# A change to a kernel

A Trainium2 kernel in Tile for eight cores. Each change is traced through the code before it is run; then its result is given, and at the end why.

## The inputs

From the reference program:

~~~python
D_MODEL = 1024
BATCH = 1
SEQ = 2048
DEPTH = 1
MEM_LEN = 256
ATT_WIDTH = D_MODEL // 2
HEAD_DIM = 64
N_ATT_HEADS = ATT_WIDTH // HEAD_DIM
CONV_WIDTH = D_MODEL - ATT_WIDTH
CONV_K = 3
DILATED_PATTERNS = ((128, 1), (512, 4), (2048, 16))
N_MEM_HEADS = 4
MEM_HEAD_DIM = D_MODEL // N_MEM_HEADS
D_FF = 4 * D_MODEL
NORM_EPS = 1e-6
NEG_INF = -1e30
IN_COLS = 3 * ATT_WIDTH + 3 * CONV_WIDTH
kernel_name = "hybrid_dilated_attn_shortconv_block"
_drawn_inputs = setup_float32
def setup_float32(seed: int = 0) -> dict:
    key = jax.random.key(0)
    ks = jax.random.split(key, 17)
    f32 = jnp.float32
    def dense(k, fan_in, shape, gain=1.0):
        return jax.random.normal(k, shape, f32) * (gain * fan_in ** -0.5)
    def gain(k, n):
        return 1.0 + 0.02 * jax.random.normal(k, (n,), f32)
    return {
        "x": jax.random.normal(ks[0], (BATCH, SEQ, D_MODEL), f32),
        "mem": jax.random.normal(ks[1], (BATCH, MEM_LEN, D_MODEL), f32),
        "g_mix": gain(ks[2], D_MODEL),
        "w_in": dense(ks[3], D_MODEL, (D_MODEL, IN_COLS)),
        "conv_w": dense(ks[4], CONV_K, (CONV_K, CONV_WIDTH)),
        "g_attn_out": gain(ks[5], ATT_WIDTH),
        "g_conv_out": gain(ks[6], CONV_WIDTH),
        "w_out": dense(ks[7], D_MODEL, (D_MODEL, D_MODEL), 0.5),
        "g_xattn": gain(ks[8], D_MODEL),
        "g_mem": gain(ks[9], D_MODEL),
        "w_q_mem": dense(ks[10], D_MODEL, (D_MODEL, D_MODEL)),
        "w_kv_mem": dense(ks[11], D_MODEL, (D_MODEL, 2 * D_MODEL)),
        "w_o_mem": dense(ks[12], D_MODEL, (D_MODEL, D_MODEL), 0.5),
        "g_mlp": gain(ks[13], D_MODEL),
        "w_up": dense(ks[14], D_MODEL, (D_MODEL, D_FF)),
        "w_down": dense(ks[15], D_FF, (D_FF, D_MODEL), 0.5),
        "g_final": gain(ks[16], D_MODEL),
    }
def setup_float32(seed=0):
    import zlib
    import numpy as np
    out = dict(_drawn_inputs(seed))
    spreads = {}
    factors = {'g_mix': 3.424,
     'g_attn_out': 8.0,
     'g_conv_out': 8.0,
     'g_xattn': 8.0,
     'g_mem': 8.0,
     'g_mlp': 4.941,
     'g_final': 2.866}
    for name, (base, spread) in spreads.items():
        noise = np.random.default_rng([zlib.crc32(name.encode()), seed]).standard_normal(out[name].shape)
        drawn = base * np.exp(spread * noise) if base else spread * noise
        out[name] = __import__('jax').numpy.asarray(drawn.astype(out[name].dtype))
    for name, factor in factors.items():
        out[name] = (out[name] * factor).astype(out[name].dtype)
    return out
def setup_inputs():
    return {k: jnp.asarray(v).astype(jnp.bfloat16) for k, v in setup_float32(0).items()}
~~~

## The kernel

This version passes the check below. Parts that the changes do not touch are left out, as marked.

~~~python
import concourse.bass as bass
from concourse import mybir
from concourse.libnrt import PhysicalAddress
from concourse.replica_groups import get_dma_mask_from_physical, logical_to_physical_core_id
bf = mybir.dt.bfloat16
f32 = mybir.dt.float32
hf = mybir.dt.float16
PRE = 1.0 / 16
LN16 = 2.772588722239781
LN8 = 2.0794415416798357
A = mybir.ActivationFunctionType
Op = mybir.AluOpType
AX = mybir.AxisListType
CORES = ("core_a", "core_b", "hbm")
GROUPS = [list(range(8))]
EPS = 1e-6
NEG = -1e30
BIG = 3e38
KB = 1024
def to_root(tc, cc, sem, gall, t, src):
    for arm in tc.SwitchCoreId([mybir.EngineType.Pool], n=256):
        rank = arm.logical % 8
# ... lines 23 to 33 left out
        if rank == 0:
            cc.wait_inc(sem, total, acquire=[gall[:, t]])
def input_shard_spec():
    return {"x": (None, CORES, None), "w_kv_mem": (None, CORES)}
def kernel(tc, ins, outs):
    nc = tc.nc
    V, S, G, T = nc.vector, nc.scalar, nc.gpsimd, nc.tensor
    with (
# ... lines 42 to 47 left out
        tc.tile_pool(name="dr", bufs=1, space=bass.MemoryType.DRAM) as dr,
    ):
        def mmt(shape=(128, 512), dt=f32):
            return pm.tile(list(shape), dt, name="mm", tag="mm")
        def att(shape=(128, 512), dt=f32):
            return pa.tile(list(shape), dt, name="oo", tag="oo")
        def cvt(shape=(128, 512), dt=f32):
            return pc.tile(list(shape), dt, name="cv", tag="cv")
        def gate(dma, inst):
            tc.add_manual_dep(dma.ins, inst.ins.name,
                              mybir.DependencyInfo(mybir.DependencyClass.Sync, mybir.DependencyReason.DATA),
                              reason="pace")
        S.preload_act_table_set("natural_log_exp_and_others")
        xn = [el.tile([128, 1024], bf, name=f"xn{t}", offset=t * 2 * KB) for t in range(2)]
        gmx = sb.tile([8, 128], bf, name="gmx")
        gst = sb.tile([40, 128], bf, name="gst")
        ga = sb.tile([128, 4], bf, name="ga")
        nc.sync.dma_start(out=gmx[:], in_=ins["g_mix"].rearrange("(a b) -> a b", b=128))
        for t in range(2):
            nc.sync.dma_start(out=xn[t][:], in_=ins["x"][0, t * 128:(t + 1) * 128, :])
        def load_win(g, deps=(None, None)):
            w = wp.tile([128, 8, 512], bf, name=f"win{g}", offset=g * 8 * KB)
            for h in range(2):
                d = nc.sync.dma_start(out=w[:, h * 4:(h + 1) * 4, :],
                                      in_=ins["w_in"].rearrange("(k p) n -> p k n", p=128)[:, h * 4:(h + 1) * 4, g * 512:(g + 1) * 512])
                if deps[h] is not None:
                    gate(d, deps[h])
            return w
        win = [load_win(g) for g in range(3)]
        mn = [el.tile([128, 1024], bf, name=f"mn{t}", offset=(4 + t * 2) * KB) for t in range(2)]
        for t in range(2):
            nc.sync.dma_start(out=mn[t][:], in_=ins["mem"][0, t * 128:(t + 1) * 128, :])
        wkv = wp.tile([128, 8, 256], bf, name="wkv", offset=108 * KB)
# ... lines 81 to 87 left out
        ident = sb.tile([128, 128], bf, name="ident")
        G.memset(ident[:], 0.0)
        G.affine_select(out=ident[:], in_=ident[:], pattern=[[-1, 128]], compare_op=Op.not_equal,
                        fill=1.0, base=0, channel_multiplier=1)
        ones = sb.tile([128, 128], bf, name="ones")
        V.memset(ones[:], 1.0)
        wrm = sb.tile([128, 512], bf, name="wrm")
        V.memset(wrm[:], 0.0)
        epsc = sb.tile([128, 1], f32, name="epsc")
        V.memset(epsc[:], EPS)
        ln16 = sb.tile([128, 3], f32, name="ln16")
# ... lines 99 to 101 left out
        identh = sb.tile([128, 128], hf, name="identh")
# ... lines 103 to 106 left out
        mb = sb.tile([128, 256], f32, name="mb")
        G.memset(mb[:], 0.0)
        G.affine_select(out=mb[:, 0:128], in_=mb[:, 0:128], pattern=[[1, 128]],
                        compare_op=Op.is_ge, fill=NEG, base=0, channel_multiplier=-1)
        G.affine_select(out=mb[:, 128:256], in_=mb[:, 128:256], pattern=[[-1, 128]],
                        compare_op=Op.is_ge, fill=NEG, base=0, channel_multiplier=1)
        mb3 = sb.tile([128, 4, 128], bf, name="mb3")
        G.memset(mb3[:], 0.0)
        G.affine_select(out=mb3[:], in_=mb3[:], pattern=[[0, 4], [-1, 128]],
                        compare_op=Op.is_ge, fill=NEG, base=0, channel_multiplier=1)
        em = sb.tile([128, 2, 256], bf, name="em")
        G.memset(em[:], BIG)
        G.affine_select(out=em[:, :, 0:128], in_=em[:, :, 0:128], pattern=[[0, 2], [1, 128]],
                        compare_op=Op.is_ge, fill=0.0, base=0, channel_multiplier=-1)
        G.affine_select(out=em[:, :, 128:256], in_=em[:, :, 128:256], pattern=[[0, 2], [-1, 128]],
                        compare_op=Op.is_ge, fill=0.0, base=0, channel_multiplier=1)
        um = sb.tile([128, 4], bf, name="um")
        G.memset(um[:], 1.0)
        G.affine_select(out=um[:], in_=um[:], pattern=[[-32, 4]], compare_op=Op.is_ge, fill=0.0,
                        base=0, channel_multiplier=1)
        G.affine_select(out=um[:], in_=um[:], pattern=[[32, 4]], compare_op=Op.is_ge, fill=0.0,
                        base=31, channel_multiplier=-1)
        bm = sb.tile([128, 32], bf, name="bm")
        with nc.allow_low_precision("exact 0/1 sums"):
            V.tensor_reduce(out=bm[:], in_=ident[:].rearrange("p (u v) -> p v u", u=4), axis=AX.X, op=Op.add)
        hs = sb.tile([8, 128], bf, name="hs")
        G.memset(hs[:], 1.0)
        G.affine_select(out=hs[:], in_=hs[:], pattern=[[1, 128]], compare_op=Op.is_ge, fill=0.0,
                        base=0, channel_multiplier=-16)
        G.affine_select(out=hs[:], in_=hs[:], pattern=[[-1, 128]], compare_op=Op.is_ge, fill=0.0,
                        base=15, channel_multiplier=16)
        hm = sb.tile([128, 8, 2], f32, name="hm")
        V.memset(hm[:], 1.0)
        V.memset(hm[:, 0:1, :], 0.0)
        qa = wp.tile([68, 2048], hf, name="qa", offset=48 * KB)
        ka = wp.tile([68, 2048], hf, name="ka", offset=52 * KB)
        vT = wp.tile([64, 2048], hf, name="vT", offset=56 * KB)
        osr = wp.tile([65, 2048], hf, name="osr", offset=60 * KB)
        va = wp.tile([128, 3, 16, 65], hf, name="va", offset=112 * KB)
        kvall = wp.tile([128, 8, 2, 256], hf, name="kvall", offset=119 * KB)
        R4 = qa[64:68, :].rearrange("p (n u j) -> p n u j", n=4, u=4)
        dg = sb.tile([128, 4, 128], hf, name="dg")
        V.memset(dg[64:68], 1.0)
        G.affine_select(out=dg[64:68], in_=dg[64:68], pattern=[[1, 4], [0, 128]], compare_op=Op.is_equal,
                        fill=0.0, base=0, channel_multiplier=-1)
        V.memset(ka[64:68, :], 1.0)
        V.memset(va[:, :, :, 64:65], 1.0)
        gT = sb.tile([128, 48], f32, name="gT")
        tg = cvt((128, 1024), bf)
        T.transpose(tg[:, 0:8], gmx[:], ident[0:8, 0:8])
        V.tensor_scalar(gT[:, 0:8], tg[:, 0:8], PRE, None, op0=Op.mult)
        g_mix, g_xat, g_mlp, g_mem, g_cvo = (gT[:, 0:8], gT[:, 8:16], gT[:, 16:24], gT[:, 24:32], gT[:, 32:36])
        cw = gT[:, 36:48].rearrange("p (t c) -> p t c", t=3)
        def gb(g, a, b, n):
            return g[:, a:b].unsqueeze(2).to_broadcast([128, b - a, n])
        def bc(r, n):
            return r.unsqueeze(1).to_broadcast([r.shape[0], n, r.shape[1]])
        def rstd(name, sqt, nch, d, shape=256, pre=False, tag="rst"):
            ps = cvt()
            for k in range(nch):
                T.matmul(ps[:, 0:shape], ones[:], sqt[:, k, :], start=(k == 0), stop=(k == nch - 1))
            r = sb.tile([128, shape], f32, name=name, tag=tag, bufs=2 if tag == "rst" else 1)
            S.activation(r[:], ps[:, 0:shape], A.Ln, bias=epsc[:], scale=1.0 / d)
            if pre == 2:
                rq = sb.tile([128, shape], f32, name=name + "q")
                S.activation(rq[:], r[:], A.Exp, scale=-0.5, bias=ln16[:, 1:2])
                S.activation(r[:], r[:], A.Exp, scale=-0.5, bias=ln16[:, 0:1])
                return r, rq
            if pre:
                S.activation(r[:], r[:], A.Exp, scale=-0.5, bias=ln16[:, 0:1])
            else:
                S.activation(r[:], r[:], A.Exp, scale=-0.5)
            return r
        xg = sb.tile([128, 8, 258], hf, name="xg", tag="t1")
        sq = sb.tile([128, 8, 256], bf, name="sq", tag="t2")
        xT = sb.tile([128, 8, 256], bf, name="xT", tag="t4")
        for j in range(2):
            tp = mmt((128, 4, 256), bf)
            for kk in range(4):
                for t in range(2):
                    k = 4 * j + kk
                    T.transpose(tp[:, kk, t * 128:(t + 1) * 128], xn[t][:, k * 128:(k + 1) * 128], ident[:])
            V.tensor_tensor(xg[:, 4 * j:4 * j + 4, 2:258], tp[:], gb(g_mix, 4 * j, 4 * j + 4, 256), op=Op.mult)
            S.activation(sq[:, 4 * j:4 * j + 4, :], tp[:], A.Square)
            S.activation(xT[:, 4 * j:4 * j + 4, :], tp[:], A.Copy)
        r1, r1q = rstd("r1", sq, 8, 1024, pre=2, tag="r1")
        hx = sb.tile([128, 8, 2], hf, name="hx")
        V.tensor_tensor(hx[:], xg[:, :, 256:258], bc(r1[:, 254:256], 8), op=Op.mult)
        hall = sb.tile([128, 8, 8, 2], hf, name="hall")
        col1 = tc.collective(replica_groups=GROUPS, shared_outs=[hall[:], qa[:], ka[:], vT[:], kvall[:]], sems=5)
        cc = col1.__enter__()
        inc = cc.remote_dma_broadcast_einops(hall[:], hx[:], remote_sem=cc.sems[3], repeat="R p k t -> S p R k t")
        dsts, evs = [qa, ka, vT], []
        for g in range(3):
            sr = el.tile([128, 4, 256], hf, name=f"src{g}", offset=(8 + g * 2) * KB)
            ps = [mmt((128, 2, 256)) for _ in range(2)]
            for k in range(8):
                wv = win[g][:, k, :].rearrange("p (m c) -> p c m", c=4)
                for c in range(4):
                    T.matmul(ps[c // 2][:, c % 2, :], wv[:, c, :], xg[:, k, 2:258],
                             start=(k == 0 and c % 2 == 0), stop=(k == 7 and c % 2 == 1), skip_group_check=True)
            for j in range(2):
                ev = V.tensor_tensor(sr[:, 2 * j:2 * j + 2, :], ps[j][:], bc((r1q if g == 0 else r1)[:], 2), op=Op.mult)
            evs.append(ev)
            cc.remote_dma_broadcast_einops(
                dsts[g][0:64, :].rearrange("p (r t) -> p r t", r=8), sr[:],
                remote_sem=cc.sems[g], rearrange="R (S j) c t -> S (c j) R t")
        cc.wait_inc(cc.sems[3], inc, acquire=[hall[:]])
        for g in range(3):
            cc.wait_inc(cc.sems[g], inc, acquire=[dsts[g][:]])
        w_cg = load_win(4, (evs[1], None))
        w_xc = load_win(5, (evs[2], None))
        w_bg = load_win(3)
        wout = wp.tile([128, 8, 1024], bf, name="wout", offset=64 * KB)
        nc.sync.dma_start(out=wout[:, 4:8, :],
                          in_=ins["w_out"][512:1024].rearrange("(c p) n -> p c n", p=128))
        nc.sync.dma_start(out=wout[:, 0:4, :],
                          in_=ins["w_out"][0:512].rearrange("(m c) n -> m c n", c=4))
        wqm = wp.tile([128, 8, 1024], bf, name="wqm", offset=80 * KB)
        wom = wp.tile([128, 8, 1024], bf, name="wom", offset=96 * KB)
        for w, nm_ in ((wqm, "w_q_mem"), (wom, "w_o_mem")):
            for h in range(4):
                nc.sync.dma_start(out=w[:, 2 * h:2 * h + 2, :],
                                  in_=ins[nm_].rearrange("(k p) n -> p k n", p=128)[:, 2 * h:2 * h + 2, :])
        T.transpose(tg[:, 64:104], gst[:], ident[0:40, 0:40])
        V.tensor_copy(gT[:, 8:48], tg[:, 64:104])
        V.tensor_scalar(gT[:, 8:24], gT[:, 8:24], PRE, None, op0=Op.mult)
        memT = sb.tile([128, 8, 256], hf, name="memT", tag="t5")
        msq = sb.tile([128, 8, 256], bf, name="msq", tag="t2")
# ... lines 236 to 244 left out
        pkv = cvt((128, 2, 256))
        for a in range(2):
            for k in range(8):
                T.matmul(pkv[:, a, :], wkv[:, k, a * 128:(a + 1) * 128], memT[:, k, :], start=(k == 0), stop=(k == 7))
        kvs = sb.tile([128, 2, 256], hf, name="kvs")
        V.tensor_tensor(kvs[:], pkv[:], bc(rm[:], 2), op=Op.mult)
        inc = cc.remote_dma_broadcast_einops(kvall[:], kvs[:], remote_sem=cc.sems[4], repeat="R p a m -> S p R a m")
        cc.wait_inc(cc.sems[4], inc, acquire=[kvall[:]])
        col1.__exit__(None, None, None)
        q1 = qa[:].rearrange("d (n p) -> d n p", n=16)
        k1 = ka[:].rearrange("d (n p) -> d n p", n=16)
        v1 = vT[:].rearrange("d (n p) -> d n p", n=16)
# ... lines 257 to 259 left out
        q3 = qa[:].rearrange("d (p r) -> d r p", r=16)
        k3 = ka[:].rearrange("d (p r) -> d r p", r=16)
        v3 = vT[:].rearrange("d (p r) -> d r p", r=16)
        emf = em[:].rearrange("p a b -> p (a b)")
        mx3 = sb.tile([128, 16], f32, name="mx3")
# ... lines 265 to 271 left out
        nmx3 = sb.tile([128, 16], hf, name="nmx3")
        V.tensor_scalar(nmx3[:], mx3[:], -1.0, None, op0=Op.mult)
        idv = identh[:].rearrange("p (n u s) -> p n s u", n=4, s=8)
        def maxpass(n):
            mx = sb.tile([128, 8], f32, name="mx", tag="mx", bufs=2)
            jk = el.tile([128, 256], f32, name="mjk", offset=15 * KB)
            for g in range(4):
                ps = mmt((128, 2, 256))
                for i in range(2):
                    if g < 2:
                        b = 4 * n + 2 * g + i
                        q, c, p = q1[0:64, b, :], k1[0:64, b, :], k1[0:64, b - 1:b + 1, :]
                        lone = b == 0
                    else:
                        r = 2 * (g - 2) + i
                        q, c, p = q2[0:64, r, n, :], k2[0:64, r, n, :], k2[0:64, r, n - 1:n + 1, :]
                        lone = n == 0
                    if lone:
                        T.matmul(ps[:, i, 128:256], q, c, start=True, stop=True)
                        V.tensor_tensor_reduce(jk[:, 0:128], ps[:, i, 128:256], mb[:, 128:256], 1.0, NEG, Op.add, Op.max,
                                               mx[:, 2 * g + i:2 * g + i + 1])
                    else:
                        T.matmul(ps[:, i, :], q, p, start=True, stop=True)
                        V.tensor_tensor_reduce(jk[:], ps[:, i, :], mb[:], 1.0, NEG, Op.add, Op.max,
                                               mx[:, 2 * g + i:2 * g + i + 1])
            nmx = sb.tile([128, 8], hf, name="nmx", tag="nmx", bufs=2)
            V.tensor_scalar(nmx[:], mx[:], -1.0, None, op0=Op.mult)
            am = sb.tile([128, 4, 4], hf, name="am", tag="am", bufs=2)
            V.tensor_tensor(am[:], nmx[:, 4:8].unsqueeze(2).to_broadcast([128, 4, 4]),
                            um[:].unsqueeze(1).to_broadcast([128, 4, 4]), op=Op.mult)
            pt = att()
            T.matmul(pt[64:68, 0:128], nmx[:, 0:4], identh[:], start=True, stop=True)
            for r in range(4):
                T.matmul(pt[64:68, 128:256].rearrange("p (v r) -> p r v", r=4)[:, r, :], am[:, r, :], bm[:],
                         start=True, stop=True)
            for s in range(8):
                T.matmul(pt[64:68, 256 + s * 16:256 + (s + 1) * 16], idv[:, n, s, :], nmx3[:], start=True, stop=True)
            nm = sb.tile([128, 128], hf, name="nm", tag="nm", bufs=2)
            V.tensor_reduce(out=nm[64:68, :], in_=pt[64:68, 0:384].rearrange("p (a j) -> p j a", a=3), axis=AX.X, op=Op.min)
            V.tensor_tensor(R4[:, n], dg[64:68], bc(nm[64:68, :], 4), op=Op.mult)
        def exps(ps, rows, width):
            pT = el.tile([128, 512], bf, name="pT", tag="pT", bufs=8, offset=0)
            S.activation(pT[0:rows, 0:width], ps[0:rows, 0:width], A.Exp)
            return pT
        def span(n):
            oT = att()
            first = [True]
            def pv(dst, lhsT, rhs, last=False):
                T.matmul(dst, lhsT, rhs, start=first[0], stop=last, skip_group_check=True)
                first[0] = False
            b0 = 4 * n
            psA = mmt()
            for i in range(2):
                T.matmul(psA[:, i * 256:(i + 1) * 256], k1[:, b0 + i, :], q1[:, b0 + i:b0 + i + 2, :], start=True, stop=True)
            pA = exps(psA, 128, 512)
            psB = mmt()
            T.matmul(psB[:, 0:256], k1[:, b0 + 2, :], q1[:, b0 + 2:b0 + 4, :], start=True, stop=True)
            T.matmul(psB[:, 256:384], k1[:, b0 + 3, :], q1[:, b0 + 3, :], start=True, stop=True)
            wB = 384
            if n:
                wB = 512
                T.matmul(psB[:, 384:512], k1[:, b0 - 1, :], q1[:, b0, :], start=True, stop=True)
            pB = exps(psB, 128, wB)
            V.tensor_tensor(pA[:], pA[:], emf, op=Op.min)
            for i in range(2):
                pv(oT[0:65, i * 128:i * 128 + 256], va[:, 0, b0 + i, :], pA[:, i * 256:(i + 1) * 256])
            V.tensor_tensor(pB[:, 0:wB], pB[:, 0:wB], emf[:, 0:wB], op=Op.min)
            pv(oT[0:65, 256:512], va[:, 0, b0 + 2, :], pB[:, 0:256])
            pv(oT[0:65, 384:512], va[:, 0, b0 + 3, :], pB[:, 256:384])
            if n:
                pv(oT[0:65, 0:128], va[:, 0, b0 - 1, :], pB[:, 384:512])
            o2 = oT[0:65, :].rearrange("d (p r) -> d r p", r=4)
            if n == 0:
                ps = mmt()
                for r in range(4):
                    T.matmul(ps[:, r * 128:(r + 1) * 128], k2[:, r, 0, :], q2[:, r, 0, :], start=True, stop=True)
                pT = exps(ps, 128, 512)
                V.tensor_tensor(pT[:].rearrange("p (a b) -> p a b", a=4), pT[:].rearrange("p (a b) -> p a b", a=4),
                                em[:, 0:1, 0:128].to_broadcast([128, 4, 128]), op=Op.min)
                for r in range(4):
                    pv(o2[:, r, :], va[:, 1, r, :], pT[:, r * 128:(r + 1) * 128])
            else:
                for h in range(2):
                    ps = mmt()
                    for i in range(2):
                        r = 2 * h + i
                        T.matmul(ps[:, i * 256:i * 256 + 128], k2[:, r, n, :], q2[:, r, n, :], start=True, stop=True)
                        T.matmul(ps[:, i * 256 + 128:i * 256 + 256], k2[:, r, n - 1, :], q2[:, r, n, :], start=True, stop=True)
                    pT = exps(ps, 128, 512)
                    V.tensor_tensor(pT[:], pT[:], emf, op=Op.min)
                    for i in range(2):
                        r = 2 * h + i
                        pv(o2[:, r, :], va[:, 1, 4 * n + r, :], pT[:, i * 256:i * 256 + 128])
                        pv(o2[:, r, :], va[:, 1, 4 * n - 4 + r, :], pT[:, i * 256 + 128:i * 256 + 256])
            o3 = oT[0:65, :].rearrange("d (p r) -> d r p", r=16)
            rows = 32 * (n + 1)
            ps = mmt()
            for r in range(16):
                T.matmul(ps[0:rows, r * 32:(r + 1) * 32], k3[:, r, 0:rows], q3[:, r, 32 * n:32 * n + 32], start=True, stop=True)
            pT = exps(ps, rows, 512)
            G.affine_select(out=pT[0:rows].rearrange("p (r q) -> p r q", r=16), in_=pT[0:rows].rearrange("p (r q) -> p r q", r=16),
                            pattern=[[0, 16], [1, 32]], compare_op=Op.is_ge, fill=0.0, base=32 * n, channel_multiplier=-1)
            for r in range(16):
                pv(o3[:, r, :], va[0:rows, 2, r, :], pT[0:rows, r * 32:(r + 1) * 32], last=(r == 15))
            return S.activation(osr[:, n * 512:(n + 1) * 512], oT[0:65, :], A.Copy)
        maxpass(0)
        for p, vv in enumerate((v1, v2, v3)):
            tp = cvt((128, 16, 64), hf)
            for b in range(16):
                src = vv[:, b, :] if p != 1 else vv[:, b % 4, b // 4, :]
                T.transpose(tp[:, b, :], src, identh[0:64, 0:64])
            S.activation(va[:, p, :, 0:64], tp[:], A.Copy)
        for n in range(4):
            if n < 3:
                maxpass(n + 1)
            fin = span(n)
        od = el.tile([128, 4, 256], hf, name="od", offset=8 * KB)
        dn = sb.tile([8, 256], hf, name="dn")
        with tc.collective(replica_groups=GROUPS, shared_outs=[od[:], dn[:]], sems=1) as cc:
            i1 = cc.remote_dma_broadcast_einops(dn[:], osr[64:65, :], remote_sem=cc.sems[0],
                                                rearrange="R o (S t) -> S (R o) t")
            i2 = cc.remote_dma_broadcast_einops(od[:], osr[0:64, :], remote_sem=cc.sems[0],
                                                rearrange="R (c j) (S t) -> S (R j) c t", sizes=dict(c=4))
            cc.wait_inc(cc.sems[0], i1 + i2, acquire=[od[:], dn[:]])
        pid = V.partition_id()
        r2e = sb.tile([128, 258], f32, name="r2e")
# ... lines 398 to 400 left out
        merged = sb.tile([128, 8, 256], hf, name="merged", tag="t3")
        cnv = el.tile([128, 4, 256], f32, name="cnv", offset=16 * KB)
        for c in range(4):
            dgw = sb.tile([128, 3, 128], bf, name="dgw", tag="dgw", bufs=2)
            for tap in range(3):
                G.tensor_scalar(dgw[:, tap, :], ident[:], cw[:, tap, c:c + 1], None, op0=Op.mult)
            pcg = cvt()
            for k in range(8):
                T.matmul(pcg[:, 0:258], w_cg[:, k, c * 128:(c + 1) * 128], xg[:, k, :], start=(k == 0), stop=(k == 7))
            cgs = sb.tile([128, 258], f32, name="cgs", tag="cgs", bufs=1)
            V.tensor_tensor(cgs[:], pcg[:, 0:258], r2e[:], op=Op.mult)
            pxc = cvt()
            for k in range(8):
                T.matmul(pxc[:, 0:258], w_xc[:, k, c * 128:(c + 1) * 128], xg[:, k, :], start=(k == 0), stop=(k == 7))
            u = sb.tile([128, 258], hf, name="u", tag="u", bufs=1)
            V.tensor_tensor(u[:], pxc[:, 0:258], cgs[:], op=Op.mult)
            pbg = cvt()
            for k in range(8):
                T.matmul(pbg[:, 0:256], w_bg[:, k, c * 128:(c + 1) * 128], xg[:, k, 2:258], start=(k == 0), stop=(k == 7))
            for tap in range(3):
                T.matmul(pbg[:, 256:512], dgw[:, tap, :], u[:, tap:tap + 256], start=(tap == 0), stop=(tap == 2))
            bgs = sb.tile([128, 256], f32, name="bgs", tag="ct", bufs=1)
            V.tensor_tensor(bgs[:], pbg[:, 0:256], r1[:], op=Op.mult)
            V.tensor_tensor(cnv[:, c, :], pbg[:, 256:512], bgs[:], op=Op.mult)
        csq = sb.tile([128, 8, 256], bf, name="csq", tag="t2")
# ... lines 426 to 430 left out
        wup = []
        for g in range(8):
            w = wp.tile([128, 8, 512], bf, name=f"wup{g}", offset=g * 8 * KB)
            for h in range(2):
                d = nc.sync.dma_start(out=w[:, 4 * h:4 * h + 4, :],
                                  in_=ins["w_up"].rearrange("(k p) n -> p k n", p=128)[:, 4 * h:4 * h + 4, g * 512:(g + 1) * 512])
                if g == 0 and h == 0:
                    gate(d, fin)
            wup.append(w)
        wdn = []
        for g in range(8):
            w = wp.tile([128, 4, 1024], bf, name=f"wdn{g}", offset=(64 + g * 8) * KB)
# ... lines 443 to 446 left out
        gfb = sb.tile([128, 1024], bf, name="gfb")
        nc.scalar.dma_start(out=gfb[:], in_=ins["g_final"][:].partition_broadcast(128))
        rd = sb.tile([8, 256], f32, name="rd")
        V.reciprocal(rd[:], dn[:])
        rh = sb.tile([8, 2, 256], hf, name="rh")
# ... lines 452 to 456 left out
        at_ = el.tile([128, 4, 256], hf, name="at_", offset=10 * KB)
        V.tensor_tensor(at_[:], od[:], bc(prd[:, 0:256], 4), op=Op.mult)
        asq = sb.tile([128, 8, 256], bf, name="asq", tag="t2")
        S.activation(asq[:, 0:4, :], at_[:], A.Square)
        ra = rstd("ra", asq, 4, 512)
        gaf = sb.tile([128, 4], f32, name="gaf")
# ... lines 463 to 470 left out
        xr = sb.tile([128, 8, 256], f32, name="xr")
        x2g = sb.tile([128, 8, 258], hf, name="x2g", tag="t1")
        sq2 = sb.tile([128, 8, 256], bf, name="sq2", tag="t2")
# ... lines 474 to 483 left out
        vm = el.tile([128, 2, 4, 2, 128], hf, name="vm", offset=16 * KB)
# ... lines 485 to 490 left out
        qm = sb.tile([128, 8, 256], hf, name="qm", tag="t5")
        omT = sb.tile([128, 8, 256], hf, name="omT", tag="t3")
        for h in range(4):
# ... lines 494 to 503 left out
            mxm = sb.tile([128, 2], f32, name="mxm", tag="mxm", bufs=2)
            V.tensor_reduce(out=mxm[:], in_=pss[:], axis=AX.X, op=Op.max)
            V.tensor_scalar(mxm[:], mxm[:], -1.0 / 16, None, op0=Op.mult)
            P = el.tile([128, 2, 256], hf, name="P", tag="P", bufs=2, offset=12 * KB)
            sm = sb.tile([128, 2], f32, name="sm", tag="sm", bufs=2)
# ... lines 509 to 516 left out
            pTm = el.tile([128, 2, 256], hf, name="pTm", tag="pTm", bufs=2, offset=14 * KB)
# ... lines 518 to 528 left out
        x3g = sb.tile([128, 8, 258], hf, name="x3g", tag="t1")
        x3b = sb.tile([128, 8, 256], bf, name="x3b", tag="t4")
# ... lines 531 to 538 left out
        aT = el.tile([128, 32, 256], bf, name="aT", offset=0)
        for i in range(16):
# ... lines 541 to 546 left out
            rl = el.tile([128, 2, 256], f32, name="rl", tag="rl", bufs=2, offset=16 * KB)
# ... lines 548 to 550 left out
        x3nt = sb.tile([128, 2, 1024], bf, name="x3nt", tag="t3")
        obt = sb.tile([128, 2, 1024], bf, name="obt", tag="t5")
        for t in range(2):
# ... lines 554 to 558 left out
            s3 = sb.tile([128, 1], f32, name=f"s3{t}")
            jk = sb.tile([128, 1024], bf, name="jk", tag="t2")
# ... lines 561 to 566 left out
        gall = wp.tile([128, 2, 8, 1024], bf, name="gall", offset=0)
# ... lines 568 to 570 left out
        cc = col3.__enter__()
        for t in range(2):
# ... lines 573 to 577 left out
            x4 = sb.tile([128, 1024], f32, name="x4", tag="t1", bufs=1)
            s4 = sb.tile([128, 2], f32, name="s4", tag="s4", bufs=2)
            for h in range(2):
                V.scalar_tensor_tensor(x4[:, h * 512:(h + 1) * 512], py[h][:], r3q[t][:], x3n[t][:, h * 512:(h + 1) * 512],
                                       op0=Op.mult, op1=Op.add)
                jk = sb.tile([128, 1024], bf, name="jk", tag="t2")
                S.activation(jk[:, 0:512], x4[:, h * 512:(h + 1) * 512], A.Square, accum_out=s4[:, h:h + 1])
            rf = sb.tile([128, 1], f32, name="rf", tag="rf", bufs=2)
# ... lines 586 to 594 left out
~~~

## The check

Each version is built for the chip and then run in the instruction-level simulator with its race detector on. The run must end, and the outputs must be finite and agree with the reference within bounds. A version can fail by a data race, a semaphore race, a deadlock, NaN or inf, wrong values, a read of memory that it has not written, or a refusal by the build. The simulator fills memory that was never written with NaN and refuses most reads of bytes that still belong to an earlier tile. Tile gives a tile its slot at its first write; tiles of one tag take their slots in the order in which the code first writes them, while other ready work may be reordered; a deadlock over slots is found when the kernel is built.

## Change 1, to the kernel above

~~~diff
--- before.py
+++ after.py
@@ -62,9 +62,9 @@
         gmx = sb.tile([8, 128], bf, name="gmx")
         gst = sb.tile([40, 128], bf, name="gst")
         ga = sb.tile([128, 4], bf, name="ga")
+        nc.sync.dma_start(out=xn[0][:], in_=ins["x"][0, 0:128, :])
+        nc.scalar.dma_start(out=xn[1][:], in_=ins["x"][0, 128:256, :])
         nc.sync.dma_start(out=gmx[:], in_=ins["g_mix"].rearrange("(a b) -> a b", b=128))
-        for t in range(2):
-            nc.sync.dma_start(out=xn[t][:], in_=ins["x"][0, t * 128:(t + 1) * 128, :])
         def load_win(g, deps=(None, None)):
             w = wp.tile([128, 8, 512], bf, name=f"win{g}", offset=g * 8 * KB)
             for h in range(2):
@@ -143,7 +143,7 @@
         vT = wp.tile([64, 2048], hf, name="vT", offset=56 * KB)
         osr = wp.tile([65, 2048], hf, name="osr", offset=60 * KB)
         va = wp.tile([128, 3, 16, 65], hf, name="va", offset=112 * KB)
-        kvall = wp.tile([128, 8, 2, 256], hf, name="kvall", offset=119 * KB)
+        kvall = wp.tile([128, 8, 2, 256], hf, name="kvall", offset=118 * KB + 256)
         R4 = qa[64:68, :].rearrange("p (n u j) -> p n u j", n=4, u=4)
         dg = sb.tile([128, 4, 128], hf, name="dg")
         V.memset(dg[64:68], 1.0)
@@ -152,7 +152,7 @@
         V.memset(ka[64:68, :], 1.0)
         V.memset(va[:, :, :, 64:65], 1.0)
         gT = sb.tile([128, 48], f32, name="gT")
-        tg = cvt((128, 1024), bf)
+        tg = mmt((128, 1024), bf)
         T.transpose(tg[:, 0:8], gmx[:], ident[0:8, 0:8])
         V.tensor_scalar(gT[:, 0:8], tg[:, 0:8], PRE, None, op0=Op.mult)
         g_mix, g_xat, g_mlp, g_mem, g_cvo = (gT[:, 0:8], gT[:, 8:16], gT[:, 16:24], gT[:, 24:32], gT[:, 32:36])
@@ -180,56 +180,52 @@
         xg = sb.tile([128, 8, 258], hf, name="xg", tag="t1")
         sq = sb.tile([128, 8, 256], bf, name="sq", tag="t2")
         xT = sb.tile([128, 8, 256], bf, name="xT", tag="t4")
-        for j in range(2):
-            tp = mmt((128, 4, 256), bf)
-            for kk in range(4):
+        tps = [cvt((128, 2, 256), bf), att((128, 2, 256), bf), cvt((128, 2, 256), bf), att((128, 2, 256), bf)]
+        for j in range(4):
+            for kk in range(2):
                 for t in range(2):
-                    k = 4 * j + kk
-                    T.transpose(tp[:, kk, t * 128:(t + 1) * 128], xn[t][:, k * 128:(k + 1) * 128], ident[:])
-            V.tensor_tensor(xg[:, 4 * j:4 * j + 4, 2:258], tp[:], gb(g_mix, 4 * j, 4 * j + 4, 256), op=Op.mult)
-            S.activation(sq[:, 4 * j:4 * j + 4, :], tp[:], A.Square)
-            S.activation(xT[:, 4 * j:4 * j + 4, :], tp[:], A.Copy)
+                    k = 2 * j + kk
+                    T.transpose(tps[j][:, kk, t * 128:(t + 1) * 128], xn[t][:, k * 128:(k + 1) * 128], ident[:])
+            if j < 2:
+                V.tensor_tensor(xg[:, 2 * j:2 * j + 2, 2:258], tps[j][:], gb(g_mix, 2 * j, 2 * j + 2, 256), op=Op.mult)
+            else:
+                for kk in range(2):
+                    k = 2 * j + kk
+                    S.activation(xg[:, k, 2:258], tps[j][:, kk, :], A.Copy, scale=g_mix[:, k:k + 1])
+        for j in range(4):
+            S.activation(sq[:, 2 * j:2 * j + 2, :], tps[j][:], A.Square)
+            V.tensor_copy(xT[:, 2 * j:2 * j + 2, :], tps[j][:])
         r1, r1q = rstd("r1", sq, 8, 1024, pre=2, tag="r1")
         hx = sb.tile([128, 8, 2], hf, name="hx")
         V.tensor_tensor(hx[:], xg[:, :, 256:258], bc(r1[:, 254:256], 8), op=Op.mult)
         hall = sb.tile([128, 8, 8, 2], hf, name="hall")
-        col1 = tc.collective(replica_groups=GROUPS, shared_outs=[hall[:], qa[:], ka[:], vT[:], kvall[:]], sems=5)
+        od = wp.tile([128, 4, 256], hf, name="od", offset=126 * KB + 256)
+        dn = sb.tile([8, 256], hf, name="dn")
+        col1 = tc.collective(replica_groups=GROUPS, shared_outs=[hall[:], qa[:], ka[:], vT[:], kvall[:], od[:], dn[:]], sems=6)
         cc = col1.__enter__()
         inc = cc.remote_dma_broadcast_einops(hall[:], hx[:], remote_sem=cc.sems[3], repeat="R p k t -> S p R k t")
-        dsts, evs = [qa, ka, vT], []
+        dsts, pace = [qa, ka, vT], {}
         for g in range(3):
             sr = el.tile([128, 4, 256], hf, name=f"src{g}", offset=(8 + g * 2) * KB)
             ps = [mmt((128, 2, 256)) for _ in range(2)]
             for k in range(8):
                 wv = win[g][:, k, :].rearrange("p (m c) -> p c m", c=4)
                 for c in range(4):
-                    T.matmul(ps[c // 2][:, c % 2, :], wv[:, c, :], xg[:, k, 2:258],
+                    pace[g, k] = T.matmul(ps[c // 2][:, c % 2, :], wv[:, c, :], xg[:, k, 2:258],
                              start=(k == 0 and c % 2 == 0), stop=(k == 7 and c % 2 == 1), skip_group_check=True)
             for j in range(2):
-                ev = V.tensor_tensor(sr[:, 2 * j:2 * j + 2, :], ps[j][:], bc((r1q if g == 0 else r1)[:], 2), op=Op.mult)
-            evs.append(ev)
+                V.tensor_tensor(sr[:, 2 * j:2 * j + 2, :], ps[j][:], bc((r1q if g == 0 else r1)[:], 2), op=Op.mult)
             cc.remote_dma_broadcast_einops(
                 dsts[g][0:64, :].rearrange("p (r t) -> p r t", r=8), sr[:],
                 remote_sem=cc.sems[g], rearrange="R (S j) c t -> S (c j) R t")
         cc.wait_inc(cc.sems[3], inc, acquire=[hall[:]])
         for g in range(3):
             cc.wait_inc(cc.sems[g], inc, acquire=[dsts[g][:]])
-        w_cg = load_win(4, (evs[1], None))
-        w_xc = load_win(5, (evs[2], None))
-        w_bg = load_win(3)
-        wout = wp.tile([128, 8, 1024], bf, name="wout", offset=64 * KB)
-        nc.sync.dma_start(out=wout[:, 4:8, :],
-                          in_=ins["w_out"][512:1024].rearrange("(c p) n -> p c n", p=128))
-        nc.sync.dma_start(out=wout[:, 0:4, :],
-                          in_=ins["w_out"][0:512].rearrange("(m c) n -> m c n", c=4))
-        wqm = wp.tile([128, 8, 1024], bf, name="wqm", offset=80 * KB)
-        wom = wp.tile([128, 8, 1024], bf, name="wom", offset=96 * KB)
-        for w, nm_ in ((wqm, "w_q_mem"), (wom, "w_o_mem")):
-            for h in range(4):
-                nc.sync.dma_start(out=w[:, 2 * h:2 * h + 2, :],
-                                  in_=ins[nm_].rearrange("(k p) n -> p k n", p=128)[:, 2 * h:2 * h + 2, :])
-        T.transpose(tg[:, 64:104], gst[:], ident[0:40, 0:40])
-        V.tensor_copy(gT[:, 8:48], tg[:, 64:104])
+        w_cg = load_win(4, (pace[1, 3], pace[1, 5]))
+        w_xc = load_win(5, (pace[2, 2], pace[2, 4]))
+        tg2 = att((128, 1024), bf)
+        T.transpose(tg2[:, 0:40], gst[:], ident[0:40, 0:40])
+        V.tensor_copy(gT[:, 8:48], tg2[:, 0:40])
         V.tensor_scalar(gT[:, 8:24], gT[:, 8:24], PRE, None, op0=Op.mult)
         memT = sb.tile([128, 8, 256], hf, name="memT", tag="t5")
         msq = sb.tile([128, 8, 256], bf, name="msq", tag="t2")
@@ -245,12 +241,23 @@
         pkv = cvt((128, 2, 256))
         for a in range(2):
             for k in range(8):
-                T.matmul(pkv[:, a, :], wkv[:, k, a * 128:(a + 1) * 128], memT[:, k, :], start=(k == 0), stop=(k == 7))
+                pace["m", a, k] = T.matmul(pkv[:, a, :], wkv[:, k, a * 128:(a + 1) * 128], memT[:, k, :], start=(k == 0), stop=(k == 7))
         kvs = sb.tile([128, 2, 256], hf, name="kvs")
         V.tensor_tensor(kvs[:], pkv[:], bc(rm[:], 2), op=Op.mult)
         inc = cc.remote_dma_broadcast_einops(kvall[:], kvs[:], remote_sem=cc.sems[4], repeat="R p a m -> S p R a m")
         cc.wait_inc(cc.sems[4], inc, acquire=[kvall[:]])
-        col1.__exit__(None, None, None)
+        w_bg = load_win(3, (pace["m", 0, 0], pace["m", 0, 0]))
+        wout = wp.tile([128, 8, 1024], bf, name="wout", offset=64 * KB)
+        gate(nc.sync.dma_start(out=wout[:, 4:8, :],
+                               in_=ins["w_out"][512:1024].rearrange("(c p) n -> p c n", p=128)), pace["m", 1, 7])
+        gate(nc.sync.dma_start(out=wout[:, 0:4, :],
+                               in_=ins["w_out"][0:512].rearrange("(m c) n -> m c n", c=4)), pace["m", 1, 7])
+        wqm = wp.tile([128, 8, 1024], bf, name="wqm", offset=80 * KB)
+        wom = wp.tile([128, 8, 1024], bf, name="wom", offset=96 * KB)
+        for w, nm_ in ((wqm, "w_q_mem"), (wom, "w_o_mem")):
+            for h in range(4):
+                gate(nc.sync.dma_start(out=w[:, 2 * h:2 * h + 2, :],
+                                       in_=ins[nm_].rearrange("(k p) n -> p k n", p=128)[:, 2 * h:2 * h + 2, :]), pace["m", 1, 7])
         q1 = qa[:].rearrange("d (n p) -> d n p", n=16)
         k1 = ka[:].rearrange("d (n p) -> d n p", n=16)
         v1 = vT[:].rearrange("d (n p) -> d n p", n=16)
@@ -272,6 +279,7 @@
         nmx3 = sb.tile([128, 16], hf, name="nmx3")
         V.tensor_scalar(nmx3[:], mx3[:], -1.0, None, op0=Op.mult)
         idv = identh[:].rearrange("p (n u s) -> p n s u", n=4, s=8)
+        o12 = wp.tile([65, 2048], f32, name="o12", offset=0)
         def maxpass(n):
             mx = sb.tile([128, 8], f32, name="mx", tag="mx", bufs=2)
             jk = el.tile([128, 256], f32, name="mjk", offset=15 * KB)
@@ -286,14 +294,11 @@
                         r = 2 * (g - 2) + i
                         q, c, p = q2[0:64, r, n, :], k2[0:64, r, n, :], k2[0:64, r, n - 1:n + 1, :]
                         lone = n == 0
-                    if lone:
-                        T.matmul(ps[:, i, 128:256], q, c, start=True, stop=True)
-                        V.tensor_tensor_reduce(jk[:, 0:128], ps[:, i, 128:256], mb[:, 128:256], 1.0, NEG, Op.add, Op.max,
-                                               mx[:, 2 * g + i:2 * g + i + 1])
-                    else:
-                        T.matmul(ps[:, i, :], q, p, start=True, stop=True)
-                        V.tensor_tensor_reduce(jk[:], ps[:, i, :], mb[:], 1.0, NEG, Op.add, Op.max,
-                                               mx[:, 2 * g + i:2 * g + i + 1])
+                    lo = 128 if lone else 0
+                    T.matmul(ps[:, i, lo:256], q, c if lone else p, start=True, stop=True)
+                    V.tensor_tensor_reduce(jk[:, lo:256], ps[:, i, lo:256], mb[:, lo:256], 1.0, NEG, Op.add, Op.max,
+                                           mx[:, 2 * g + i:2 * g + i + 1])
+                yield
             nmx = sb.tile([128, 8], hf, name="nmx", tag="nmx", bufs=2)
             V.tensor_scalar(nmx[:], mx[:], -1.0, None, op0=Op.mult)
             am = sb.tile([128, 4, 4], hf, name="am", tag="am", bufs=2)
@@ -304,14 +309,15 @@
             for r in range(4):
                 T.matmul(pt[64:68, 128:256].rearrange("p (v r) -> p r v", r=4)[:, r, :], am[:, r, :], bm[:],
                          start=True, stop=True)
-            for s in range(8):
-                T.matmul(pt[64:68, 256 + s * 16:256 + (s + 1) * 16], idv[:, n, s, :], nmx3[:], start=True, stop=True)
+            for e in range(8):
+                T.matmul(pt[64:68, 256 + e * 16:256 + (e + 1) * 16], idv[:, n, e, :], nmx3[:], start=True, stop=True)
             nm = sb.tile([128, 128], hf, name="nm", tag="nm", bufs=2)
             V.tensor_reduce(out=nm[64:68, :], in_=pt[64:68, 0:384].rearrange("p (a j) -> p j a", a=3), axis=AX.X, op=Op.min)
             V.tensor_tensor(R4[:, n], dg[64:68], bc(nm[64:68, :], 4), op=Op.mult)
-        def exps(ps, rows, width):
+            yield
+        def exps(ps, width):
             pT = el.tile([128, 512], bf, name="pT", tag="pT", bufs=8, offset=0)
-            S.activation(pT[0:rows, 0:width], ps[0:rows, 0:width], A.Exp)
+            S.activation(pT[:, 0:width], ps[:, 0:width], A.Exp)
             return pT
         def span(n):
             oT = att()
@@ -323,7 +329,9 @@
             psA = mmt()
             for i in range(2):
                 T.matmul(psA[:, i * 256:(i + 1) * 256], k1[:, b0 + i, :], q1[:, b0 + i:b0 + i + 2, :], start=True, stop=True)
-            pA = exps(psA, 128, 512)
+            pA = exps(psA, 512)
+            V.tensor_tensor(pA[:], pA[:], emf, op=Op.min)
+            yield
             psB = mmt()
             T.matmul(psB[:, 0:256], k1[:, b0 + 2, :], q1[:, b0 + 2:b0 + 4, :], start=True, stop=True)
             T.matmul(psB[:, 256:384], k1[:, b0 + 3, :], q1[:, b0 + 3, :], start=True, stop=True)
@@ -331,25 +339,28 @@
             if n:
                 wB = 512
                 T.matmul(psB[:, 384:512], k1[:, b0 - 1, :], q1[:, b0, :], start=True, stop=True)
-            pB = exps(psB, 128, wB)
-            V.tensor_tensor(pA[:], pA[:], emf, op=Op.min)
+            pB = exps(psB, wB)
+            V.tensor_tensor(pB[:, 0:wB], pB[:, 0:wB], emf[:, 0:wB], op=Op.min)
             for i in range(2):
                 pv(oT[0:65, i * 128:i * 128 + 256], va[:, 0, b0 + i, :], pA[:, i * 256:(i + 1) * 256])
-            V.tensor_tensor(pB[:, 0:wB], pB[:, 0:wB], emf[:, 0:wB], op=Op.min)
-            pv(oT[0:65, 256:512], va[:, 0, b0 + 2, :], pB[:, 0:256])
-            pv(oT[0:65, 384:512], va[:, 0, b0 + 3, :], pB[:, 256:384])
-            if n:
-                pv(oT[0:65, 0:128], va[:, 0, b0 - 1, :], pB[:, 384:512])
+            yield
             o2 = oT[0:65, :].rearrange("d (p r) -> d r p", r=4)
+            def pvB():
+                pv(oT[0:65, 256:512], va[:, 0, b0 + 2, :], pB[:, 0:256])
+                pv(oT[0:65, 384:512], va[:, 0, b0 + 3, :], pB[:, 256:384])
+                if n:
+                    pv(oT[0:65, 0:128], va[:, 0, b0 - 1, :], pB[:, 384:512])
             if n == 0:
                 ps = mmt()
                 for r in range(4):
                     T.matmul(ps[:, r * 128:(r + 1) * 128], k2[:, r, 0, :], q2[:, r, 0, :], start=True, stop=True)
-                pT = exps(ps, 128, 512)
+                pT = exps(ps, 512)
                 V.tensor_tensor(pT[:].rearrange("p (a b) -> p a b", a=4), pT[:].rearrange("p (a b) -> p a b", a=4),
                                 em[:, 0:1, 0:128].to_broadcast([128, 4, 128]), op=Op.min)
+                pvB()
+                yield
                 for r in range(4):
-                    pv(o2[:, r, :], va[:, 1, r, :], pT[:, r * 128:(r + 1) * 128])
+                    pv(o2[:, r, :], va[:, 1, r, :], pT[:, r * 128:(r + 1) * 128], last=(r == 3))
             else:
                 for h in range(2):
                     ps = mmt()
@@ -357,42 +368,62 @@
                         r = 2 * h + i
                         T.matmul(ps[:, i * 256:i * 256 + 128], k2[:, r, n, :], q2[:, r, n, :], start=True, stop=True)
                         T.matmul(ps[:, i * 256 + 128:i * 256 + 256], k2[:, r, n - 1, :], q2[:, r, n, :], start=True, stop=True)
-                    pT = exps(ps, 128, 512)
+                    pT = exps(ps, 512)
                     V.tensor_tensor(pT[:], pT[:], emf, op=Op.min)
+                    if h == 0:
+                        pvB()
+                    yield
                     for i in range(2):
                         r = 2 * h + i
                         pv(o2[:, r, :], va[:, 1, 4 * n + r, :], pT[:, i * 256:i * 256 + 128])
-                        pv(o2[:, r, :], va[:, 1, 4 * n - 4 + r, :], pT[:, i * 256 + 128:i * 256 + 256])
-            o3 = oT[0:65, :].rearrange("d (p r) -> d r p", r=16)
-            rows = 32 * (n + 1)
+                        pv(o2[:, r, :], va[:, 1, 4 * n - 4 + r, :], pT[:, i * 256 + 128:i * 256 + 256], last=(r == 3))
+            S.activation(o12[:, n * 512:(n + 1) * 512], oT[0:65, :], A.Copy)
+        def wide(t):
             ps = mmt()
-            for r in range(16):
-                T.matmul(ps[0:rows, r * 32:(r + 1) * 32], k3[:, r, 0:rows], q3[:, r, 32 * n:32 * n + 32], start=True, stop=True)
-            pT = exps(ps, rows, 512)
-            G.affine_select(out=pT[0:rows].rearrange("p (r q) -> p r q", r=16), in_=pT[0:rows].rearrange("p (r q) -> p r q", r=16),
-                            pattern=[[0, 16], [1, 32]], compare_op=Op.is_ge, fill=0.0, base=32 * n, channel_multiplier=-1)
-            for r in range(16):
-                pv(o3[:, r, :], va[0:rows, 2, r, :], pT[0:rows, r * 32:(r + 1) * 32], last=(r == 15))
-            return S.activation(osr[:, n * 512:(n + 1) * 512], oT[0:65, :], A.Copy)
-        maxpass(0)
+            for i in range(4):
+                r = 4 * t + i
+                T.matmul(ps[:, i * 128:(i + 1) * 128], k3[:, r, :], q3[:, r, :], start=True, stop=True)
+            pT = exps(ps, 512)
+            if t % 2:
+                G.affine_select(out=pT[:].rearrange("p (r q) -> p r q", r=4), in_=pT[:].rearrange("p (r q) -> p r q", r=4),
+                                pattern=[[0, 4], [1, 128]], compare_op=Op.is_ge, fill=0.0, base=0, channel_multiplier=-1)
+            else:
+                V.tensor_tensor(pT[:].rearrange("p (a b) -> p a b", a=4), pT[:].rearrange("p (a b) -> p a b", a=4),
+                                em[:, 0:1, 0:128].to_broadcast([128, 4, 128]), op=Op.min)
+            yield
+            o3 = att((128, 4, 128))
+            for i in range(4):
+                T.matmul(o3[0:65, i, :], va[:, 2, 4 * t + i, :], pT[:, i * 128:(i + 1) * 128], start=True, stop=True)
+            V.tensor_tensor(osr[:].rearrange("d (p r) -> d r p", r=16)[:, 4 * t:4 * t + 4, :], o3[0:65],
+                            o12[:].rearrange("d (p r) -> d r p", r=16)[:, 4 * t:4 * t + 4, :], op=Op.add)
+        def mix(*gens):
+            gens = list(gens)
+            while gens:
+                for g in list(gens):
+                    if next(g, 1) == 1:
+                        gens.remove(g)
+        mix(maxpass(0))
         for p, vv in enumerate((v1, v2, v3)):
             tp = cvt((128, 16, 64), hf)
             for b in range(16):
                 src = vv[:, b, :] if p != 1 else vv[:, b % 4, b // 4, :]
                 T.transpose(tp[:, b, :], src, identh[0:64, 0:64])
             S.activation(va[:, p, :, 0:64], tp[:], A.Copy)
-        for n in range(4):
-            if n < 3:
-                maxpass(n + 1)
-            fin = span(n)
-        od = el.tile([128, 4, 256], hf, name="od", offset=8 * KB)
-        dn = sb.tile([8, 256], hf, name="dn")
-        with tc.collective(replica_groups=GROUPS, shared_outs=[od[:], dn[:]], sems=1) as cc:
-            i1 = cc.remote_dma_broadcast_einops(dn[:], osr[64:65, :], remote_sem=cc.sems[0],
-                                                rearrange="R o (S t) -> S (R o) t")
-            i2 = cc.remote_dma_broadcast_einops(od[:], osr[0:64, :], remote_sem=cc.sems[0],
-                                                rearrange="R (c j) (S t) -> S (R j) c t", sizes=dict(c=4))
-            cc.wait_inc(cc.sems[0], i1 + i2, acquire=[od[:], dn[:]])
+        for n in range(3):
+            mix(maxpass(n + 1), span(n))
+        ws = [wide(t) for t in range(4)]
+        def heads():
+            for w in ws:
+                next(w)
+                yield
+        mix(span(3), heads())
+        mix(*ws)
+        i1 = cc.remote_dma_broadcast_einops(dn[:], osr[64:65, :], remote_sem=cc.sems[5],
+                                            rearrange="R o (S t) -> S (R o) t")
+        i2 = cc.remote_dma_broadcast_einops(od[:], osr[0:64, :], remote_sem=cc.sems[5],
+                                            rearrange="R (c j) (S t) -> S (R j) c t", sizes=dict(c=4))
+        cc.wait_inc(cc.sems[5], i1 + i2, acquire=[od[:], dn[:]])
+        col1.__exit__(None, None, None)
         pid = V.partition_id()
         r2e = sb.tile([128, 258], f32, name="r2e")
         V.tensor_copy(xg[:, :, 0:2], hall[:, bass.ds((pid + 7) % 8, 1), :, :].rearrange("p o k t -> p (o k) t"))
@@ -400,25 +431,28 @@
         V.tensor_tensor(r2e[:, 2:258], r1[:], r1[:], op=Op.mult)
         merged = sb.tile([128, 8, 256], hf, name="merged", tag="t3")
         cnv = el.tile([128, 4, 256], f32, name="cnv", offset=16 * KB)
+        cgs = wp.tile([128, 4, 258], f32, name="cgs", offset=8 * KB)
+        u = wp.tile([128, 4, 258], hf, name="u", offset=13 * KB)
+        dgw = wp.tile([128, 4, 3, 128], bf, name="dgw", offset=16 * KB)
         for c in range(4):
-            dgw = sb.tile([128, 3, 128], bf, name="dgw", tag="dgw", bufs=2)
             for tap in range(3):
-                G.tensor_scalar(dgw[:, tap, :], ident[:], cw[:, tap, c:c + 1], None, op0=Op.mult)
+                G.tensor_scalar(dgw[:, c, tap, :], ident[:], cw[:, tap, c:c + 1], None, op0=Op.mult)
+        for c in range(4):
             pcg = cvt()
             for k in range(8):
                 T.matmul(pcg[:, 0:258], w_cg[:, k, c * 128:(c + 1) * 128], xg[:, k, :], start=(k == 0), stop=(k == 7))
-            cgs = sb.tile([128, 258], f32, name="cgs", tag="cgs", bufs=1)
-            V.tensor_tensor(cgs[:], pcg[:, 0:258], r2e[:], op=Op.mult)
+            V.tensor_tensor(cgs[:, c, :], pcg[:, 0:258], r2e[:], op=Op.mult)
+        for c in range(4):
             pxc = cvt()
             for k in range(8):
                 T.matmul(pxc[:, 0:258], w_xc[:, k, c * 128:(c + 1) * 128], xg[:, k, :], start=(k == 0), stop=(k == 7))
-            u = sb.tile([128, 258], hf, name="u", tag="u", bufs=1)
-            V.tensor_tensor(u[:], pxc[:, 0:258], cgs[:], op=Op.mult)
+            V.tensor_tensor(u[:, c, :], pxc[:, 0:258], cgs[:, c, :], op=Op.mult)
+        for c in range(4):
             pbg = cvt()
             for k in range(8):
                 T.matmul(pbg[:, 0:256], w_bg[:, k, c * 128:(c + 1) * 128], xg[:, k, 2:258], start=(k == 0), stop=(k == 7))
             for tap in range(3):
-                T.matmul(pbg[:, 256:512], dgw[:, tap, :], u[:, tap:tap + 256], start=(tap == 0), stop=(tap == 2))
+                T.matmul(pbg[:, 256:512], dgw[:, c, tap, :], u[:, c, tap:tap + 256], start=(tap == 0), stop=(tap == 2))
             bgs = sb.tile([128, 256], f32, name="bgs", tag="ct", bufs=1)
             V.tensor_tensor(bgs[:], pbg[:, 0:256], r1[:], op=Op.mult)
             V.tensor_tensor(cnv[:, c, :], pbg[:, 256:512], bgs[:], op=Op.mult)
@@ -428,14 +462,15 @@
         for c in range(4):
             V.scalar_tensor_tensor(merged[:, 4 + c, :], cnv[:, c, :], g_cvo[:, c:c + 1], rc[:],
                                    op0=Op.mult, op1=Op.mult)
+        rd = sb.tile([8, 256], f32, name="rd")
+        fin = V.reciprocal(rd[:], dn[:])
         wup = []
         for g in range(8):
             w = wp.tile([128, 8, 512], bf, name=f"wup{g}", offset=g * 8 * KB)
             for h in range(2):
                 d = nc.sync.dma_start(out=w[:, 4 * h:4 * h + 4, :],
                                   in_=ins["w_up"].rearrange("(k p) n -> p k n", p=128)[:, 4 * h:4 * h + 4, g * 512:(g + 1) * 512])
-                if g == 0 and h == 0:
-                    gate(d, fin)
+                gate(d, fin)
             wup.append(w)
         wdn = []
         for g in range(8):
@@ -446,8 +481,6 @@
             wdn.append(w)
         gfb = sb.tile([128, 1024], bf, name="gfb")
         nc.scalar.dma_start(out=gfb[:], in_=ins["g_final"][:].partition_broadcast(128))
-        rd = sb.tile([8, 256], f32, name="rd")
-        V.reciprocal(rd[:], dn[:])
         rh = sb.tile([8, 2, 256], hf, name="rh")
         V.tensor_copy(rh[:, 0, :], rd[:])
         V.tensor_tensor(rh[:, 1, :], rd[:], rh[:, 0, :], op=Op.subtract)
~~~

### Trace

1. Hunks in order.
 - x loads move ahead of gmx; `xn[1]` moves to the scalar queue.
 - kvall moves to `118 * KB + 256`.
 - `tg` becomes an `mmt` tile.
 - The transposes go into four `tps` tiles (tags cv, oo); half of xg is written by S with a scale; xT is now written by V.
 - `od` moves to wp at `126 * KB + 256`, `dn` is made earlier, both join col1, and sems goes from 5 to 6.
 - `pace` matmuls gate w_cg, w_xc, w_bg, wout, wqm and wom; `tg2` is an `att` tile.
 - `o12` is f32 in wp at 0. maxpass and span become generators, `wide` handles pattern 3, and `mix` interleaves.
 - The dn/od exchange uses `sems[5]` before col1's exit.
 - cgs, u and dgw become whole tiles in wp at 8, 13 and 16 KB.
 - `fin` becomes the reciprocal of dn and gates every wup DMA.

2. wp layout. va is 3·16·65·2 = 6240 bytes from 114688, ending at 120928; kvall starts at 120832+256 = 121088, so it clears va. kvall's 8192 bytes end at 129280, exactly od's start. od's 2048 bytes end at 131328. The earlier top was wdn7's end, 131072, so wp grows by 256 bytes. sb loses cgs (1032), u (516) and two dgw buffers (1536), so total use falls. Whether wp has a declared size is in the omitted lines 42 to 47; nothing printed sets one.

3. Does wdn7 (122880 to 131072) overwrite od before `V.tensor_tensor(at_[:], od[:], ...)`, which comes later in the code? They overlap from 129280. Tile gives wdn7 its slot at first write, after od's release, which depends on all of od's accessors, at_ included. So wdn7's load waits. Does that wait close a cycle? at_ needs od, rd, rh and prd, none of which comes from wdn7 as far as printed. The load is last of the wdn loop, so nothing printed that at_ needs stands behind it. Closed.

4. Other wp reuse. o12 is 2048·4 = 8192 bytes, exactly win0's place, and win0's last reader is the g=0 matmul. cgs is 4·258·4 = 4128, ending at 12320; u starts at 13312 and ends at 15376; both lie in win1. dgw is 3072 bytes in win2. w_bg, w_cg and w_xc hold 24 to 48 KB, so none is touched. wup0 to wup2 come later and take these bytes after release.

5. Transposes. Each tps tile is [128,2,256] bf, 1024 bytes, within a bank. j=0 covers k=0,1; j=1 k=2,3; j=3 k=6,7. V writes xg for k 0 to 3, S for 4 to 7, so all eight chunks have columns 2:258. The scale `g_mix[:, k:k+1]` is an f32 [128,1] SBUF operand from gT, written after tg; the Trainium skill's ScalarE page allows a per-partition pointer scale. Two tiles of each tag live at once: could tps[2] wait on tps[0]'s Square, which the code lists after S's reads of tps[2]? The Square of tps[0] does not depend on tps[2], and ready work may be reordered, so no cycle follows even with one slot. V and S reading one bank is serialized by Tile's bank tracking.

6. tg and tg2. tg is read only in `tg[:, 0:8]`; the later 40 columns go to `tg2[:, 0:40]` and are copied from there. No old tg column is read under the new name.

7. Gates. w_cg waits for pace[1,3] and pace[1,5], w_xc for pace[2,2] and pace[2,4], w_bg for pace["m",0,0], the rest for pace["m",1,7]. Do any of these matmuls need a DMA queued behind them on sync? They read win0 to win2, wkv and memT, all loaded earlier. wom (96 to 112 KB) overlaps wkv (108 to 112), whose last read is the gate itself. No cycle.

8. Collective. The removed second collective had its own entry over od and dn. Both are now in col1's `shared_outs`, at places nothing else uses until exit: od's bytes meet only wdn7, and dn has its own sb tile. A fast peer may therefore write od while this core is still in span without harm. `sems[5]` carries only i1 and i2, and the wait is for i1 + i2, so no partial count can meet it.

9. Is qa, a shared out of the open collective, safely written by `V.tensor_tensor(R4[:, n], ...)`? Peers write only `dsts[g][0:64, :]`; R4 is rows 64 to 68, and `acquire=[dsts[g][:]]` precedes maxpass. Sent sources stay whole too: src0 to src2 lie at 8 to 14 KB of el, while pT uses 0 to 8 KB and mjk starts at 15 KB. kvs and hx are their own tiles.

10. mix by hand. `next(g, 1)` returns None on a yield and 1 at the end. For n=0, maxpass(1) yields after each g and once after R4; span(0) yields after pA, pB and pattern 2. Every generator runs to its end. maxpass(0) finishes before span(0), and maxpass(3) ends in the mix with span(2), so all R4 columns exist before `wide` reads q3.

11. span accumulation. The first pv covers columns 0:256 with start; the next, 128:384, adds on 128:256 and overwrites where bits are clear; pvB fills 256:512. By the PSUM page, another start in the same bank would clear the bits, but `first[0]` allows one per oT, and interleaved maxpass writes go to other tiles, which do not share a bank while live. Pattern 2 follows with last at r=3. pvB is called once in each branch. For a middle n=2, psB's fourth block uses k1[:, 7] and pv uses va[:, 0, 7]. For n=3, b0=12 and the last block is 15.

12. wide. For t=0, r=0..3; for t=3, r=12..15. Scores are [key, query], 128 by 128, so the causal condition is query − key ≥ 0. Odd t's select computes exactly this; even t takes min with `em[:, 0:1, 0:128]`, which holds BIG there and 0 elsewhere. More masked pairs are exponentiated than before: could a masked value survive? Min with 0 or a fill of 0 removes a finite masked value in either branch.

13. pT slots: in span(3) with heads, pA, w0, pB, w1, pT, w2, pT, w3 make eight tiles for bufs=8. The four held wide tiles do not block span(3)'s four, and earlier tiles are released by span(2)'s finished pv.

14. o3 has four disjoint column blocks, each start and stop, so a cleared bit of an earlier finished block loses nothing. The add takes one PSUM input (o3) and one SBUF input (o12), both from partition 0, within VectorE's one-PSUM limit. o12's 2048 columns are written by the four spans before `mix(*ws)`. The four t fill all 16 r in osr, row 64 included, so denominators add as before.

15. Convolution and fin. cgs, u and dgw are each written per c before reading. pbg's second group starts after the first stopped, so its clear costs nothing. `fin` reads dn after its acquire; wup waits on V, and V's work before it needs only w_cg, w_xc, w_bg and hall. No hang.

16. Weighing: no fault was followed to a failure. The riskiest new access is the peers' write of od inside col1, closed by od's listing in `shared_outs` at bytes otherwise unused until wdn7, which waits for od's release. What remains is the unseen wp declaration and how the collective treats a longer span. The forecast is a pass.

Verdict before the run: it passes the check (chance of passing: 80 in 100).

### Result

The version passed the check.

## Why change 1 passed

A near version read memory that it had not written, or went out of bounds:

~~~text
concourse.bass_interp.WorkerFailure: Worker process crashed during simulation: 1 (exit code 1), 2 (exit code 1), 3 (exit code 1), 4 (exit code 1), 5 (exit code 1), 6 (exit code 1), 7 (exit code 1), 8 (exit code 1)
Worker 1 raised RuntimeError: Attempt to read data for sbuf tensor o12_508 (id: 62) accessed memory that's potentially conflicting with
- win0_123 (line 69, id: 11)
(The other workers' errors are in this exception's `raised`, and on stderr.)
~~~

From that version to this one:

~~~diff
--- before.py
+++ after.py
@@ -385,5 +385,4 @@
                 T.matmul(ps[:, i * 128:(i + 1) * 128], k3[:, r, :], q3[:, r, :], start=True, stop=True)
             pT = exps(ps, 512)
-            eng = G if t % 2 else V
             if t % 2:
                 G.affine_select(out=pT[:].rearrange("p (r q) -> p r q", r=4), in_=pT[:].rearrange("p (r q) -> p r q", r=4),
@@ -413,5 +412,11 @@
         for n in range(3):
             mix(maxpass(n + 1), span(n))
-        mix(span(3), wide(0), wide(1), wide(2), wide(3))
+        ws = [wide(t) for t in range(4)]
+        def heads():
+            for w in ws:
+                next(w)
+                yield
+        mix(span(3), heads())
+        mix(*ws)
         i1 = cc.remote_dma_broadcast_einops(dn[:], osr[64:65, :], remote_sem=cc.sems[5],
                                             rearrange="R o (S t) -> S (R o) t")
~~~

Every `wide(t)` ends with an add that reads `o12[:].rearrange("d (p r) -> d r p", r=16)[:, 4 * t:4 * t + 4, :]`. For each r this runs over all 128 values of p, so it touches 128 of the columns 1536 to 2047, which only `span(3)` writes, in its last `S.activation(o12[:, n * 512:(n + 1) * 512], ...)`. Tile draws the read-after-write dependence from the order in which the code emits the instructions, so the emission order from the generators decides.

Here `heads()` takes only the first `next(w)` of each `wide`, up to its `yield`. `mix(span(3), heads())` runs `span(3)` to its end, and `mix(*ws)` emits the adds only after that.

The near version called `mix(span(3), wide(0), wide(1), wide(2), wide(3))`. `span(3)` yields four times, so its copy into o12 came on the fifth round. Each `wide` yields once, so the adds came on the second. Together the four adds read the 512 columns not yet written under o12.

o12 lies at offset 0 over win0, which matches the message: a read of `o12_508` conflicting with `win0_123`. The message names no instruction; likely it was the add of `wide(0)`, the first emitted. The rule comes from the code's emission order and the message.

On a chip. No chip run of this version is shown, and a pass in the simulator leaves that open.

The trace in hindsight. Step 14 decided it: "o12's 2048 columns are written by the four spans before `mix(*ws)`". It gave this one sentence; step 10 counted yields only for n=0, and step 13 followed `mix(span(3), heads())` only for its pT slots. Step 16 called the peers' write of od the riskiest access; the near run shows it was the read of o12.

Step 15 is false: "V's work before it needs only w_cg, w_xc, w_bg and hall". It also needs r1, rc and the G-made dgw behind `pbg`. Step 7 is inexact too: "They read win0 to win2, wkv and memT, all loaded earlier". The gating matmuls are those of g=1, g=2 and pkv, which do not read win0, and those of g=1 and g=2 do read xg; xg is computed, and memT is made in left-out lines.

The pass settles the open doubts on wp's size (step 2) and col1's longer span (step 16) for the simulator. Left-out lines lay behind step 2 (the pool), step 3 (the wdn loads, prd) and step 7 (wkv's load).

To carry over. When generators interleave emission, count the yields before each producer's last write and before each consumer's read. A strided view that crosses every block needs all the blocks written first in emission order.
